# A change to a kernel

A Trainium2 kernel in raw Bass. Each change is traced through the code before it is run; then its result is given, and at the end why.

## The inputs

From the reference program:

~~~python
D_MODEL = 2048
BATCH = 1
SEQ = 256
DEPTH = 1
DEC_BATCH = 8
DEC_SEQ = 1
PAST_LEN = 2048
PAGE_SIZE = 128
HEAD_DIM = 128
N_HEADS = D_MODEL // HEAD_DIM
H_SB = N_HEADS // 2
H_FOX = N_HEADS - H_SB
D_SB = H_SB * HEAD_DIM
D_FOX = H_FOX * HEAD_DIM
D_IN = 3 * D_SB + 3 * D_FOX + H_FOX
SCALE = HEAD_DIM ** -0.5
Q_BLOCK = 128
N_GROUPS = 4
EXPERTS_PER_GROUP = 8
N_EXPERTS = N_GROUPS * EXPERTS_PER_GROUP
D_EXPERT = D_MODEL // 8
TOP_K_EXPERT = 2
RMS_EPS = 1e-6
kernel_name = "hymba_style_stickbreak_fox_hmoe_step"
_drawn_inputs = setup_inputs
def setup_inputs(seed: int = 0) -> dict:
    key = jax.random.key(seed)
    ks = jax.random.split(key, 24)
    n_pages = PAST_LEN // PAGE_SIZE
    n_used = DEC_BATCH * n_pages
    n_phys = n_used + max(1, n_used // 4)
    nrm = lambda k, shape, s=1.0: jax.random.normal(k, shape, jnp.float32) * s
    ds = D_MODEL ** -0.5
    page_table = jax.random.permutation(ks[0], n_phys)[:n_used].astype(jnp.int32).reshape(DEC_BATCH, n_pages)
    return {
        "x_prompt": nrm(ks[1], (BATCH, SEQ, D_MODEL)),
        "x_sample": nrm(ks[2], (DEC_BATCH, DEC_SEQ, D_MODEL)),
        "cache_sb_k": nrm(ks[3], (DEPTH, n_phys, PAGE_SIZE, H_SB, HEAD_DIM)),
        "cache_sb_v": nrm(ks[4], (DEPTH, n_phys, PAGE_SIZE, H_SB, HEAD_DIM)),
        "cache_fox_k": nrm(ks[5], (DEPTH, n_phys, PAGE_SIZE, H_FOX, HEAD_DIM)),
        "cache_fox_v": nrm(ks[6], (DEPTH, n_phys, PAGE_SIZE, H_FOX, HEAD_DIM)),
        "cache_fox_logf": jax.nn.log_sigmoid(3.0 + nrm(ks[7], (DEPTH, n_phys, PAGE_SIZE, H_FOX), 0.5)),
        "page_table": page_table,
        "norm_attn_g": 1.0 + nrm(ks[8], (DEPTH, D_MODEL), 0.02),
        "w_in": nrm(ks[9], (DEPTH, D_MODEL, D_IN), ds),
        "b_forget": 3.0 + nrm(ks[10], (DEPTH, H_FOX), 0.5),
        "g_sb_out": 1.0 + nrm(ks[11], (DEPTH, D_SB), 0.02),
        "g_fox_out": 1.0 + nrm(ks[12], (DEPTH, D_FOX), 0.02),
        "w_out": nrm(ks[13], (DEPTH, D_MODEL, D_MODEL), ds),
        "norm_ffn_g": 1.0 + nrm(ks[14], (DEPTH, D_MODEL), 0.02),
        "w_router_group": nrm(ks[15], (DEPTH, D_MODEL, N_GROUPS), ds),
        "b_router_group": nrm(ks[16], (DEPTH, N_GROUPS), 0.01),
        "w_router_expert": nrm(ks[17], (DEPTH, N_GROUPS, D_MODEL, EXPERTS_PER_GROUP), ds),
        "b_router_expert": nrm(ks[18], (DEPTH, N_GROUPS, EXPERTS_PER_GROUP), 0.01),
        "w_expert_gate": nrm(ks[19], (DEPTH, N_EXPERTS, D_MODEL, D_EXPERT), ds),
        "w_expert_up": nrm(ks[20], (DEPTH, N_EXPERTS, D_MODEL, D_EXPERT), ds),
        "w_expert_down": nrm(ks[21], (DEPTH, N_EXPERTS, D_EXPERT, D_MODEL), D_EXPERT ** -0.5),
        "norm_final_g": 1.0 + nrm(ks[22], (D_MODEL,), 0.02),
    }
def setup_inputs(seed=0):
    import zlib
    import numpy as np
    out = dict(_drawn_inputs(seed))
    spreads = {}
    factors = {'g_sb_out': 4.413,
     'b_router_group': 48.017,
     'norm_final_g': 7.909,
     'g_fox_out': 7.379,
     'norm_ffn_g': 3.379,
     'b_router_expert': 8.0}
    for name, (base, spread) in spreads.items():
        noise = np.random.default_rng([zlib.crc32(name.encode()), seed]).standard_normal(out[name].shape)
        drawn = base * np.exp(spread * noise) if base else spread * noise
        out[name] = __import__('jax').numpy.asarray(drawn.astype(out[name].dtype))
    for name, factor in factors.items():
        out[name] = (out[name] * factor).astype(out[name].dtype)
    return out
~~~

## The kernel

This version passes the check below. Parts that the changes do not touch are left out, as marked.

~~~python
import math
from contextlib import ExitStack
import concourse.bass as bass
from concourse import mybir
F32 = mybir.dt.float32
I32 = mybir.dt.int32
ALU = mybir.AluOpType
ACT = mybir.ActivationFunctionType
AX = mybir.AxisListType.X
P = 128
D = 2048
SEQ = 256
NB = 8
T = SEQ + NB
HD = 128
H = 8
KC = D // P
# ... lines 18 to 22 left out
NE = NG * EPG
FE = D // 8
SLOTS = 64
# ... lines 26 to 30 left out
TILES = [(0, P), (P, P), (SEQ, NB)]
# ... lines 32 to 36 left out
class Steps:
    def __init__(self, eng, sem):
        self.eng, self.sem, self.base, self.n = eng, sem, 0, 0
    def step(self, ins):
        self.n += 1
        ins.then_inc(self.sem, 1)
        self.eng.wait_ge(self.sem, self.base + self.n)
# ... lines 44 to 49 left out
def wait_past(eng, sem, value):
    if not isinstance(value, int) or value > 0:
        eng.wait_ge(sem, value)
# ... lines 53 to 74 left out
def score_page(dve, S, kring, qb, Z, p):
# ... lines 76 to 79 left out
    for g in range(2):
        for h in range(H):
            k = kring[:, u, g, h * HD:(h + 1) * HD]
            ins = dve.tensor_tensor_reduce(k, k, qb[:, (g * H + h) * HD:(g * H + h + 1) * HD], 1.0, 0.0,
                                           ALU.mult, ALU.add, Z[:, n % 2, g, h, t:t + 1])
    ins.then_inc(S["kused"], 1)
def broadcast_queries(pe, S, banks, lastq, qpart, n):
    for i in range(4):
        mm = pe.matmul(banks[i][:, :], lastq[:, n:n + 1].to_broadcast([P, P]), qpart[:, i * 512:(i + 1) * 512],
                       start=True, stop=True)
    mm.then_inc(S["bcast"], 1)
def copy_queries(nc, act, S, banks, qb, n):
    act.wait_ge(S["bcast"], n + 1)
    wait_past(act, S["kused"], PAGES * n)
    for i in range(4):
        nc.scalar.activation(qb[:, i * 512:(i + 1) * 512], banks[i][:, :], ACT.Copy).then_inc(S["qb"], 1)
# ... lines 96 to 98 left out
BEFORE = [Q_SLOT.count(i) for i in range(6)]
FIRST = [BEFORE[i] + (6 if i >= 4 else 2) for i in range(6)]
Q_HEADS = [0, 1, 2, 3, 8, 9, 10, 14, 15, 11, 12, 13]
HALF_POS = [i % 4 for i in range(20)] + [0, 1, 4, 5, 6, 7, 2, 3, 0, 1, 4, 5]
def load_expert(eng, a, ws, W, s, e):
    k = s
    if k % 3 == 2:
        dst = ws[:, s, :].rearrange("p (j d) -> p j d", j=2)
        src = a["w_expert_down"][0].rearrange("e (p j) d -> e p j d", p=P)[bass.ds(e, 1)].rearrange("a p j d -> (a p) j d")
    else:
        dst = ws[:, s, :]
# ... lines 110 to 115 stand in the diff
    eng.dma_start(ws[:, s, :].rearrange("p (c n) -> p c n", n=512),
                  w_out[:, 8 * r:8 * r + 8, q * 512:(q + 1) * 512]).then_inc(W[s], 16)
def hybrid_step(nc, a, outs, u_rows, y_rows):
    (y_prompt, y_sample, sbk_p, sbv_p, fxk_p, fxv_p, logf_p, sbk_s, sbv_s, fxk_s, fxv_s, logf_s) = outs
    ctx = ExitStack()
    with ctx:
        def sem(name):
            return nc.alloc_semaphore(name=name)
        def sb(name, shape, dt=F32, where=ctx):
            return where.enter_context(nc.sbuf_tensor(name, shape, dt))
        bank = [ctx.enter_context(nc.psum_tensor(f"bank{i}", [P, 512], F32)) for i in range(8)]
        ident = sb("ident", [P, P])
# ... lines 128 to 138 left out
        xT = sb("xT", [P, KC, T])
        xn = sb("xn", [P, KC, T])
        qo = sb("qo", [P, 2 * H, T])
# ... lines 142 to 148 left out
        pick_tok = xg[:, 1152:1152 + 4 * P].rearrange("p (i t s) -> p i t s", i=2, t=2)
        xgT = sb("xgT", [P, KC, P])
        dest = sb("dest", [P, BLOCKS], I32)
        gates = sb("gates", [P, 3, 2])
# ... lines 153 to 159 left out
        sqs = sb("sqs", [P, KC, NB])
        srs = sb("srs", [P, 2 * NB])
        ws = sb("ws", [P, 6, KC * 256])
        W = [sem(f"w_slot{i}") for i in range(6)]
# ... lines 164 to 174 left out
        S = {n: sem("b_" + n) for n in B_SEMS.split()}
        E = {n: sem("d_" + n) for n in "xg xgp xgT".split()}
# ... lines 177 to 200 left out
        ssq = sb("xsq", [P, 3], where=bctx)
        rms = sb("xrms", [P, 3], where=bctx)
# ... lines 203 to 214 left out
        class start:
            def sync(sp):
                def q_chunk(n):
                    c0 = (n // 4) * 3 * H * HD + (n % 4) * 256
                    sp.dma_start(chunk(n), w_in[:, :, c0:c0 + 256]).then_inc(W[Q_SLOT[n]], 16)
# ... lines 220 to 226 left out
                for t in (2, 0, 1):
                    lo, n = TILES[t]
                    src = a["x_prompt"][0, lo:lo + n] if t < 2 else a["x_sample"].rearrange("b s d -> (b s) d")
                    sp.dma_start(xrow[0:n, t, :], src).then_inc(A[f"x{t}"], 16)
# ... lines 231 to 239 left out
                sp.wait_ge(A["sq"], 1)
                q_chunk(4)
                sp.wait_ge(A["tp"], 9)
                sp.wait_ge(A["sq"], 3)
# ... lines 244 to 267 left out
                for p in range(PAGES, LEAD):
                    u = p % 4
                    last = max(i for i in range(2 * PAGES) if HALF_POS[i] // 2 == u)
                    if last < 2 * PAGES - 1:
                        sp.wait_ge(A["hused"], last + 1)
# ... lines 273 to 313 left out
            def scalar(act):
# ... lines 315 to 318 left out
                nc.scalar.activation(rms[:, :], ones[:, 0:3], ACT.Sqrt).then_inc(A["warm"], 1)
                for i, t in enumerate((2, 0, 1)):
                    n = TILES[t][1]
                    act.wait_ge(A[f"x{t}"], 16)
                    wait_past(act, A["sq"], i)
                    nc.scalar.activation(xn[0:n, 0:H, 0:SEQ], xrow[0:n, t, :].rearrange("p (a f) -> p a f", f=SEQ), ACT.Square,
                                         accum_out=ssq[0:n, t:t + 1]).then_inc(A["sq"], 1)
                act.wait_ge(A["ms"], 1)
                nc.scalar.activation(rms[:, :], rms[:, :], ACT.Sqrt).then_inc(A["sqrt"], 1)
                for k in range(2, 4):
                    act.wait_ge(A["tp"], 6 + k)
                    nc.scalar.activation(xT[:, 4 * k:4 * k + 4, P:SEQ], bank[4 + k][:, :].rearrange("p (a f) -> p a f", f=P),
                                         ACT.Copy).then_inc(A["teva"], 1)
# ... lines 332 to 336 left out
                def head(k):
                    act.wait_ge(A["q_done"], k + 1)
                    nc.scalar.activation(qo[:, Q_HEADS[k], :], bank[4 + k % 4][:, 0:T], ACT.Copy).then_inc(A["q_evac"], 1)
                def partial(i):
                    act.wait_ge(A["qp"], 2 * i + 2)
                    nc.scalar.activation(qpart[:, i * 512:(i + 1) * 512], bank[i][:, :], ACT.Copy).then_inc(A["qpc"], 1)
# ... lines 343 to 345 left out
                for i in range(2):
                    nc.scalar.activation(qb[:, i * 512:(i + 1) * 512], bank[i][:, :], ACT.Copy).then_inc(S["qb"], 1)
# ... lines 348 to 365 left out
                for i in range(2, 4):
                    nc.scalar.activation(qb[:, i * 512:(i + 1) * 512], bank[i][:, :], ACT.Copy).then_inc(S["qb"], 1)
# ... lines 368 to 375 left out
            def tensor(pe):
# ... lines 377 to 393 left out
                pe.transpose(bank[0][:, 0:48], grow[:, :], ident[0:48, 0:48]).then_inc(A["small"], 1)
# ... lines 395 to 413 left out
                def partial(n):
                    pe.wait_ge(W[Q_SLOT[n]], 32 if n in (5, 6, 7) else 16)
# ... lines 416 to 437 left out
                for half in range(2):
                    out = bank[2 + half]
                    pe.matmul(out[:, :], tri_gt[:, :], LFT[:, half * 512:(half + 1) * 512], start=True, stop=False,
                              skip_group_check=True)
# ... lines 442 to 491 left out
            def vector(dve):
# ... lines 493 to 497 left out
                def score_half(i):
# ... lines 499 to 501 left out
                    dve.wait_ge(A[f"kh{u}"], 16 * (1 + sum(HALF_POS[j] == u for j in range(i))))
                    for h in range(H):
                        k = khalf[:, u, h * HD:(h + 1) * HD]
                        ins = dve.tensor_tensor_reduce(k, k, qb[:, (g * H + h) * HD:(g * H + h + 1) * HD], 1.0, 0.0,
                                                       ALU.mult, ALU.add, Z[:, 0, g, h, t:t + 1])
                    if i < 2 * PAGES - 1:
                        ins.then_inc(A["hused"], 1)
                    else:
                        ins.then_inc(S["kused"], PAGES)
                dve.wait_ge(A["tp"], 1)
                dve.tensor_copy(xT[:, :, SEQ:T], bank[4][:, 0:KC * NB].rearrange("p (c n) -> p c n", n=NB)).then_inc(A["tev"], 1)
# ... lines 513 to 516 left out
                dve.wait_ge(A["sq"], 3)
                dve.tensor_scalar(rms[:, :], ssq[:, :], 1.0 / D, EPS, ALU.mult, ALU.add).then_inc(A["ms"], 1)
# ... lines 519 to 521 left out
                dve.wait_ge(A["sqrt"], 1)
                dve.reciprocal(rcol[:, :], rms[:, :]).then_inc(A["rc"], 1)
# ... lines 524 to 529 left out
                dve.tensor_copy(rstd[:, :], bank[1][:, 0:T]).then_inc(A["rbc"], 1)
# ... lines 531 to 549 left out
                dve.tensor_copy(fpart[:, :], bank[6][:, 0:T]).then_inc(A["fgc"], 1)
# ... lines 551 to 585 left out
        C = {n: sem("c_" + n) for n in C_SEMS.split()}
# ... lines 587 to 594 left out
        experts(nc, ctx, ws, W, a, ident, ones, iota, gcol, lastq, xT, xn, qo, xgT, in_slot, in_pair, pick_tmp, pick_tok, wr, br, bank, sem, E, dest, gates, extra,
                many, destc, drow, sqs, srs, y_prompt, y_sample, y_rows)
# ... lines 597 to 608 left out
PLACE = ROUTE + 11
OWN = STEPS - 13
G_FFN, G_GRP = 16, 32
ROUTE_BIG = 1.0e30
HALF = SLOTS // 2
def token_cols(qo, t, c):
    return qo[:, 8 * t + c // 2, c % 2 * P:(c % 2 + 1) * P]
class Carve:
    def __init__(self, buf):
        self.buf, self.at = buf, 0
    def __call__(self, *shape):
        n = math.prod(shape)
        view = self.buf[:, self.at:self.at + n]
        self.at += n
# ... lines 623 to 657 left out
def attention_and_route(nc, a, ident, ones, tri_ge, tri_lt, neg_sb, neg_fx, pick, lastq, seg, gcol, xT, xn, qo, lf, qpart,
# ... lines 659 to 663 left out
    with ctx:
        def sb(name, shape, dt=F32):
            return ctx.enter_context(nc.sbuf_tensor(name, shape, dt))
# ... lines 667 to 714 left out
        fin = [sb(f"fin{i}", [P, H * NB]) for i in range(6)]
# ... lines 716 to 722 left out
        def scores_read(eng, u):
# ... lines 724 to 726 left out
            eng.wait_ge(S["zf"] if g else S["t"], h + 1)
        def rest_read(eng, u):
# ... lines 729 to 731 left out
            eng.wait_ge(S["pT"] if g else S["t"], h + 1)
# ... lines 733 to 763 left out
        def _(pool):
# ... lines 765 to 769 left out
            pool.memset(gates[:, :, :], 0.0).then_inc(S["pad"], 1)
# ... lines 771 to 793 left out
            for n in range(2):
                own.step(pool.tensor_tensor(pick_tmp.rearrange("p t k s -> p (t k) s"), in_slot.rearrange("p t k s -> p (t k) s"),
                                            over(in_pair[:, :, :, n].rearrange("p t k -> p (t k)"), P), ALU.mult))
                pool.tensor_tensor(pick_tok[:, n, :, :], pick_tmp[:, :, 0, :], pick_tmp[:, :, 1, :], ALU.add).then_inc(E["xg"], 1)
                pool.wait_ge(E["xg"], n + 1)
        @block.tensor
        def _(pe):
# ... lines 801 to 827 left out
            def rows(src):
# ... lines 829 to 831 left out
            def prompt_head(u, piece, g, h):
                key, val = key_of(u), vT[u % 2]
                if piece == 0:
# ... lines 835 to 839 left out
                    if g == 0:
                        pe.matmul(z[:, 0:SEQ], key[:, 0:P], qo[:, h, 0:SEQ], start=True, stop=True)
                        pe.matmul(z[:, SEQ:384], key[:, P:SEQ], qo[:, h, P:SEQ], start=True, stop=True).then_inc(S["sbz"], 1)
# ... lines 843 to 853 left out
                elif piece == 2:
                    rest_read(pe, u - 1)
                    if g == 0:
                        pe.wait_ge(S["sp"], h + 1)
                        pe.matmul(bank[CB][:, 0:384], tri_ge[:, :], stay[:, :], start=True, stop=False, skip_group_check=True)
                        pe.matmul(bank[CB][:, P:SEQ], ones[:, :], stay[:, SEQ:384], start=False, stop=True,
                                  skip_group_check=True).then_inc(S["C"], 1)
# ... lines 861 to 903 left out
            def out_rows(o):
                j, half = divmod(o, 2)
# ... lines 906 to 1070 left out
        def _(act):
# ... lines 1072 to 1078 left out
            def projected(s):
# ... lines 1080 to 1086 left out
                last = 2 * (phi - 2) + 1 if i == 1 else 2 * (phi - 1) + i % 2
# ... lines 1088 to 1215 left out
        def _(dve):
# ... lines 1217 to 1261 left out
            def prompt_head(u, piece, g, h):
                def diag_op(buf, mask, op):
                    for lo in (0, SEQ):
                        ins = dve.tensor_tensor(buf[:, lo:lo + P], buf[:, lo:lo + P], mask[:, :], op)
# ... lines 1266 to 1268 left out
                if piece == 0:
                    if g:
# ... lines 1271 to 1274 left out
                        dve.tensor_reduce(nmax[:, 1:2], zf[:, P:384], AX, ALU.max, negate=True).then_inc(S["zf"], 1)
# ... lines 1276 to 1278 left out
                    if g:
                        dve.tensor_tensor(QK[:, h, :], qo[:, H + h, SEQ:T], key_of(u)[:, SEQ:T], ALU.mult).then_inc(S["own_kv"], 1)
                        dve.wait_ge(S["evac"], 4 * (u // 2) + u % 2 + 7)
                        dve.tensor_copy(VN[:, h, :], vT[u % 2][:, SEQ:T]).then_inc(S["own_kv"], 1)
# ... lines 1283 to 1398 left out
            def sample_out():
                qs, xs = qo[:, :, SEQ:T], xs_pc[:, :, :].rearrange("p n c -> p c n")
                tt(sqs[:, :, :], qs, qs, ALU.mult)
                dve.tensor_reduce(sred[:, :].rearrange("p (g n) -> p g n", g=2), sqs[:, :, :].rearrange("p (g h) n -> p g n h", g=2),
                                  AX, ALU.add).then_inc(C["sfox"], 1)
# ... lines 1404 to 1416 left out
                dve.tensor_reduce(sred[:, 0:NB], sqs[:, :, :].rearrange("p c n -> p n c"), AX, ALU.add).then_inc(C["sres"], 1)
# ... lines 1418 to 1420 left out
                dve.tensor_scalar(srs[:, 0:NB], bank[2][:, 16:16 + NB], 1.0 / D, EPS, ALU.mult, ALU.add).then_inc(C["sms2"], 1)
# ... lines 1422 to 1434 left out
            dve.tensor_reduce(mxp[:, :], by_head(zx[:, :]), AX, ALU.max).then_inc(S["mx"], 1)
            dve.wait_ge(S["mxT"], 1)
            own.step(dve.tensor_reduce(m8[:, :], bank[CH][0:H, 0:P], AX, ALU.max))
            dve.tensor_scalar(diag[:, :], ident[0:H, 0:H], m8[:, 0:1], None, ALU.mult).then_inc(S["diag"], 1)
# ... lines 1439 to 1450 left out
            for s in range(STEPS):
# ... lines 1452 to 1480 left out
                if s == ROUTE - 2:
                    dve.wait_ge(C["ss2"], 1)
                    dve.tensor_scalar(rst[:, 0, :], bank[5][:, 0:SEQ], 1.0 / D, EPS, ALU.mult, ALU.add).then_inc(C["ms2"], 1)
                    dve.wait_ge(C["sqrt2"], 1)
                    own.step(dve.reciprocal(rstd[:, 0, :], rst[:, 0, :]))
                    dve.tensor_tensor(fold[:, :], ident[:, 0:NG + NE], ident[:, 64:64 + NG + NE], ALU.add).then_inc(C["lpc"], 1)
# ... lines 1487 to 1504 left out
                if s == OWN:
# ... lines 1506 to 1515 left out
                    own.step(dve.reciprocal(rec[:, :], den[:, :]))
# ... lines 1517 to 1521 left out
            own.step(dve.tensor_tensor(qo[:, H:2 * H, SEQ:T], hb(num), hb(rec), ALU.mult))
            sample_out()
        bstack.close()
def experts(nc, ctx, ws, W, a, ident, ones, iota, gcol, lastq, xT, xn, qo, xgT, in_slot, in_pair, pick_tmp, pick_tok, wr, br, bank, sem, E, dest, gates, extra,
            many, destc, drow, sqs, srs, y_prompt, y_sample, y_rows):
    def sb(name, shape, dt=F32, where=ctx):
# ... lines 1528 to 1533 stand in the diff
    gf_s = sb("gf_s", [P, P])
    g_s = sb("g_s", [P, 2])
    h_s = sb("h_s", [P, P])
    x_s = sb("x_s", [P, NB, KC])
    y_s = sb("y_s", [P, 2, P])
# ... lines 1539 to 1545 stand in the diff
                              (("lg", NG + NE), ("re", NE), ("tmp", NE), ("oh0", NE), ("oh1", NE)))
    rg, gsel, r2 = (sb(f"s_{n}", [M, 1, k], where=dctx) for n, k in (("rg", NG), ("gsel", NG), ("r2", 5)))
    gmx, top0, top1 = (sb(f"s_{n}", [M, 1], where=dctx) for n in ("gmx", "top0", "top1"))
    eid = sb("s_eid", [M, 1, 2], where=dctx)
    gu = [sb(f"gu{k}", [P, 256], where=dctx) for k in range(2)]
    si = [sb(f"si{k}", [P, 2, SLOTS], where=dctx) for k in range(2)]
    hT = [sb(f"hT{k}", [P, 2, SLOTS], where=dctx) for k in range(2)]
    ys = [sb(f"ys{k}", [P, 1024], where=dctx) for k in range(2)]
    pad = sb("pad", [1, 8], where=dctx)
    E = {**E, **{n: sem("d_" + n) for n in (
        "sel gu0 gu1 guc0 guc1 t0 t1 si0 si1 h0 h1 y0 y1 yc0 yc1 yst0 yst1 pad gf sf sun sl slc sr2 sr2e dst dve").split()}}
# ... lines 1557 to 1563 stand in the diff
        with eng.If(in_use(eng, 0) > 0):
            with eng.Fori(EXP_PAIRS, PAIRS) as n:
                with eng.If(in_use(eng, 2 * (n - EXP_PAIRS)) > 0):
                    pair(n)
    with nc.Block() as block:
        @block.sync
# ... lines 1570 to 1579 stand in the diff
                    for k in range(3 * blk_, 3 * blk_ + 3):
                        free(k, n)
                        load_expert(sp, a, ws, W, k, e)
# ... lines 1583 to 1600 stand in the diff
            def tokens(n):
                pool.tensor_tensor(pick_tmp.rearrange("p t k s -> p (t k) s"), in_slot.rearrange("p t k s -> p (t k) s"),
                                   over(in_pair[:, :, :, n].rearrange("p t k -> p (t k)"), P), ALU.mult).then_inc(E["sel"], 1)
                pool.wait_ge(E["sel"], n - 1)
                wait_past(pool, E["xgp"], 4 * n - 4)
                pool.tensor_tensor(pick_tok[:, n % 2, :, :], pick_tmp[:, :, 0, :], pick_tmp[:, :, 1, :], ALU.add).then_inc(E["xg"], 1)
                pool.wait_ge(E["xg"], n + 1)
            def scatter(n, k, rows):
                pool.indirect_dma_start(y_half, bass.IndirectOffsetOnAxis(ap=dest[0:rows, 2 * n + k:2 * n + k + 1], axis=0),
                                        ys[k][0:rows, :], None,
                                        bounds_check=4 * T - 1, oob_is_err=False).then_inc(E[f"yst{k}"], 16)
            def store(n):
                for k in range(2):
# ... lines 1614 to 1617 left out
                    with pool.Else():
                        scatter(n, k, SLOTS)
# ... lines 1620 to 1634 left out
            for k in range(2):
                pool.wait_ge(E[f"yst{k}"], 16 * EXP_PAIRS)
            pool.memset(pad[:, 0:1], 0.0).then_inc(E["pad"], 1)
            for n in range(EXP_PAIRS, PAIRS):
                with pool.If(used[n - EXP_PAIRS] > 0):
# ... lines 1640 to 1643 left out
                    pool.memset(pad[:, n - EXP_PAIRS + 1:n - EXP_PAIRS + 2], 0.0).then_inc(E["pad"], 1)
            pool.memset(pad[:, 7:8], 0.0).then_inc(F["all"], 1)
        @block.tensor
        def _(pe):
            def tokens(n, stored, i):
                pe.wait_ge(E["xg"], n + 1)
                wait_past(pe, E["yc0"], 2 * stored)
                wait_past(pe, E["yc1"], 2 * stored)
                for k in range(4):
                    for c in range(4):
                        for t in range(2):
# ... lines 1655 to 1665 stand in the diff
                    mm = pe.matmul(bank[2 * k][SLOTS:P, 0:256], lhs, ws[:, wu, c * 256:(c + 1) * 256],
                                   start=(c == 0), stop=(c == KC - 1))
                mm.then_inc(E[f"gu{k}"], 1)
            def turn_over(k, n):
                pe.wait_ge(E[f"guc{k}"], n + 1)
                for j in range(2):
                    mm = pe.transpose(bank[2 * k + 1][:, j * P:(j + 1) * P], gu[k][:, :].rearrange("s (p j) -> s j p", j=2)[:, j, :],
                                  ident[:, :])
                mm.then_inc(E[f"t{k}"], 1)
            def down(k, n):
                wd = 3 * k + 2
                pe.wait_ge(W[wd], 16 * (n + FIRST[wd]))
                pe.wait_ge(E[f"h{k}"], n + 1)
                for dc in range(2):
                    for j in range(2):
                        for q in range(4):
                            h0, d0 = q // 2 * HALF, j * D + q % 2 * 1024 + dc * 512
                            mm = pe.matmul(bank[4 + 2 * k + dc][q * HALF:(q + 1) * HALF, :], hT[k][:, j, h0:h0 + HALF],
                                           ws[:, wd, d0:d0 + 512], start=(j == 0), stop=(j == 1))
# ... lines 1685 to 1690 left out
            def sample_logits():
                pe.wait_ge(E["sun"], 1)
                for c in range(KC):
                    for r0 in (0, HALF):
                        mm = pe.matmul(bank[3][r0:r0 + NB, P:P + NG + NE], xn[:, c, SEQ:T], wr[:, c, 0:NG + NE],
                                       start=(c == 0), stop=(c == KC - 1))
                mm.then_inc(E["sl"], 1)
            def sample_rest():
                pe.wait_ge(E["yc0"], 2 * EXP_PAIRS - 2)
                pe.wait_ge(E["dst"], 1)
                pe.wait_ge(F["sel"], 1)
                pe.transpose(bank[4][:, 0:P], x_s[:, :, :].rearrange("p n c -> p (n c)"), ident[:, :])
                pe.matmul(bank[4][:, P:P + 2], spread[:, :], gates[0:NB, 2, :], start=True, stop=True).then_inc(F["hs"], 1)
            def pair(n, ahead, first=False, last=False, i=0):
                pe.wait_ge(E["xgT"], 4 * n + 4)
                gate_up(0, n)
                if last:
# ... lines 1708 to 1714 stand in the diff
                if ahead:
                    tokens(n + 1, n, i)
                if first:
                    pe.wait_ge(E["slc"], 3)
# ... lines 1719 to 1721 left out
                if last:
# ... lines 1723 to 1726 left out
            with pe.Fori(0, EXP_PAIRS // 2 - 1) as m:
                for i in range(2):
                    pair(2 * m + 1 + i, True, i=i)
            pair(EXP_PAIRS - 1, False, last=True)
            with pe.If(in_use(pe, 0) > 0):
                for n in range(EXP_PAIRS, PAIRS):
# ... lines 1733 to 1747 stand in the diff
            def tokens(n):
                wait_past(act, E["gu1"], n)
                for k in range(4):
                    act.wait_ge(E["xgp"], 4 * n + k + 1)
                    nc.scalar.activation(xgT[:, 4 * k:4 * k + 4, :].rearrange("p c (b s) -> p c b s", b=2)[:, :, :, NB:SLOTS],
                                         bank[4 + k][:, :].rearrange("p (c b s) -> p c b s", c=4, b=2)[:, :, :, NB:SLOTS],
                                         ACT.Copy).then_inc(E["xgT"], 1)
            def silu(k, n):
# ... lines 1756 to 1758 left out
                nc.scalar.activation(si[k][:, :, :], gv[:, :, 0:SLOTS], ACT.Silu).then_inc(E[f"si{k}"], 1)
            def pair(n, ahead, last=False):
                if last:
                    act.wait_ge(F["hs"], 1)
                    nc.scalar.activation(h_s[:, :], bank[4][:, 0:P], ACT.Copy).then_inc(F["hsc"], 1)
                    nc.scalar.activation(g_s[:, :], bank[4][:, P:P + 2], ACT.Copy).then_inc(F["hsc"], 1)
# ... lines 1765 to 1770 left out
                for i in range(2):
                    nc.scalar.activation(ys[1][:, i * 512:(i + 1) * 512], bank[6 + i][:, :], ACT.Copy).then_inc(E["yc1"], 1)
# ... lines 1773 to 1775 left out
            act.dma_start(gf[:, :], a["norm_final_g"].rearrange("(a d) -> a d", a=1).to_broadcast([P, D])).then_inc(E["gf"], 16)
            gsrc = a["norm_final_g"].rearrange("(o c d) -> o c d", o=1, d=P)
            for n in range(NB):
                act.dma_start(gf_s[n * KC:(n + 1) * KC, :], gsrc.rearrange("o c d -> (o c) d")).then_inc(F["gfs"], 16)
            act.wait_ge(E["sr2"], 1)
            nc.scalar.activation(r2[:, :, :], r2[:, :, :], ACT.Exp).then_inc(E["sr2e"], 1)
            pair(0, True)
            with act.Fori(1, EXP_PAIRS - 1) as n:
# ... lines 1784 to 1799 stand in the diff
            def sample_norm():
                xs, un = xT[:, :, SEQ:T], xn[:, :, SEQ:T]
                dve.wait_ge(E["sf"], 1)
                own.step(dve.tensor_tensor(xs, xs, bank[3][:, 0:P].rearrange("p (c n) -> p c n", n=NB), ALU.add))
                own.step(dve.tensor_copy(x_s[:, :, :], xs.rearrange("p c n -> p n c")))
                own.step(dve.tensor_tensor(sqs[:, :, :], xs, over(gcol[:, G_FFN:G_FFN + KC], NB), ALU.mult))
                to_all = srs[:, 0:NB].rearrange("p (o n) -> p o n", o=1).to_broadcast([P, KC, NB])
                dve.tensor_tensor(un, sqs[:, :, :], to_all, ALU.mult).then_inc(E["sun"], 1)
            def sample_route():
# ... lines 1809 to 1812 left out
                def red(out, x, op):
                    own.step(dve.tensor_reduce(out, x, AX, op))
# ... lines 1815 to 1835 left out
                dve.tensor_tensor(gates[0:M, 2:3, 1], gates[0:M, 2:3, 0], r2[:, :, NG], ALU.mult).then_inc(E["dst"], 1)
            def pair(n, first=False):
# ... lines 1838 to 1843 left out
                for k in range(2):
# ... lines 1845 to 1847 left out
                    dve.tensor_tensor(hT[k][:, :, :], si[k][:, :, :], uv[:, :, SLOTS:P], ALU.mult).then_inc(E[f"h{k}"], 1)
# ... lines 1849 to 1851 left out
                    dve.tensor_copy(ys[0][:, i * 512:(i + 1) * 512], bank[4 + i][:, :]).then_inc(E["yc0"], 1)
            pair(0, True)
            with dve.Fori(1, EXP_PAIRS) as n:
# ... lines 1855 to 1903 stand in the diff
        "b_router_group", "w_router_expert", "b_router_expert", "w_expert_gate", "w_expert_up", "w_expert_down",
        "norm_final_g"]
_KV_P, _KV_S = (1, 1, SEQ, H, HD), (1, NB, 1, H, HD)
_OUTS = [(1, SEQ, D), (NB, 1, D), _KV_P, _KV_P, _KV_P, _KV_P, (1, 1, SEQ, H), _KV_S, _KV_S, _KV_S, _KV_S, (1, NB, 1, H)]
def kernel(**inputs):
# ... lines 1909 to 1918 left out
    outs = [nc.dram_tensor(f"out_{i}", shape, F32, kind="ExternalOutput").ap() for i, shape in enumerate(_OUTS)]
    u_rows = nc.dram_tensor("u_rows", (T, D), F32).ap()
    y_rows = nc.dram_tensor("y_rows", (2 * T, D), F32).ap()
# ... lines 1922 to 1924 left out
~~~

## The check

Each version is built for the chip and then run in the instruction-level simulator with its race detector on. The run must end, and the outputs must be finite and agree with the reference within bounds. A version can fail by a data race, a semaphore race, a deadlock, NaN or inf, wrong values, a read of memory that it has not written, or a refusal by the build. The simulator fills memory that was never written with NaN and refuses most reads of bytes that still belong to an earlier tile.

## Change 1, to the kernel above

~~~diff
--- before.py
+++ after.py
@@ -110,6 +110,11 @@
         w = a["w_expert_gate" if k % 3 == 0 else "w_expert_up"][0].rearrange("e (p c) f -> e p (c f)", p=P)
         src = w[bass.ds(e, 1)].rearrange("a p f -> (a p) f")
     eng.dma_start(dst, src).then_inc(W[s], 16)
+def load_up_halves(eng, a, ws, first_half, W, s, e):
+    w = a["w_expert_up"][0].rearrange("e (p c) f -> e p (c f)", p=P)
+    for i, landed in enumerate((first_half, W[s])):
+        cols = slice(i * KC * 128, (i + 1) * KC * 128)
+        eng.dma_start(ws[:, s, cols], w[e, :, cols]).then_inc(landed, 16)
 def load_out(eng, a, ws, W, j, s):
     w_out = a["w_out"][0].rearrange("(c p) n -> p c n", p=P)
     q, r = divmod(j, 2)
@@ -1528,6 +1533,7 @@
         return where.enter_context(nc.sbuf_tensor(name, shape, dt))
     gf = sb("gf", [P, D])
     ssq = sb("ssq", [P, 3])
+    sqp = sb("sqp", [P, 2, 4])
     rms = sb("rms", [P, 3])
     spread = sb("spread", [NB, P])
     same = sb("same", [P, P])
@@ -1539,7 +1545,11 @@
     rows = ws[:, :, :].rearrange("p s (a d) -> p (s a) d", d=D)
     hr = rows[:, 0:2, :]
     yr = rows[:, 3:7, :].rearrange("p (t k) d -> p t k d", k=2)
+    hg = rows[:, 7:9, :]
     junk = rows[:, 9, :]
+    junk2 = rows[:, 11, :]
+    gf_sq = rows[:, 10, 2 * P:3 * P]
+    dg = rows[:, 10, 0:2 * P].rearrange("p (k s) -> p k s", k=2)
     dctx = ExitStack()
     M = HALF + NB
     lg, re_, tmp, oh0, oh1 = (sb(f"s_{n}", [M, 1, k], where=dctx) for n, k in
@@ -1557,7 +1567,7 @@
     y_half = y_rows.rearrange("r (c d) -> (r c) d", c=2)
     EXP_PAIRS = NE // 2
     F = {n: sem("e_" + n) for n in ("sel hs hsc hp half all gs0 gs1 g00 g01 g10 g11 sums sum0 sum1 sqs sq0 sq1 mss tot ms0 ms1 "
-                                    "sqrts sqrt0 sqrt1 outs out0 out1 st dve gfs pool").split()}
+                                    "sqrts sqrt0 sqrt1 outs out0 out1 st dve gfs pool uh dg h1 hg0 hg1 rs out1b").split()}
     def in_use(eng, i):
         return eng.value_load(extra[0:1, 1, bass.ds(i, 1)], min_val=0, max_val=1)
     def extra_pairs(eng, pair):
@@ -1570,10 +1580,16 @@
         def _(sp):
             def free(k, n):
                 sp.wait_ge(E[f"gu{k // 3}"] if k % 3 < 2 else E[f"y{k // 3}"], n)
-            with sp.Fori(1, EXP_PAIRS) as n:
+            with sp.Fori(1, EXP_PAIRS - 1) as n:
                 for k in (0, 1, 3, 4, 2, 5):
                     free(k, n)
                     load_expert(sp, a, ws, W, k, 2 * n + k // 3)
+            for k in (0, 1, 3, 4, 2, 5):
+                free(k, EXP_PAIRS - 1)
+                if k == 4:
+                    load_up_halves(sp, a, ws, F["uh"], W, k, NE - 1)
+                else:
+                    load_expert(sp, a, ws, W, k, 2 * (EXP_PAIRS - 1) + k // 3)
             def pair(n):
                 for blk_ in range(2):
                     e = sp.value_load(extra[0:1, 0, bass.ds((n - EXP_PAIRS) * 2 + blk_, 1)], min_val=0, max_val=NE - 1)
@@ -1583,18 +1599,13 @@
             extra_pairs(sp, pair)
             sp.wait_ge(F["all"], 1)
             for k in range(2):
-                sp.dma_start(y_s[:, k, :], y_rows[k * T + SEQ:(k + 1) * T, :].rearrange("n (c d) -> (n c) d", d=P)).then_inc(F[f"gs{k}"], 16)
-            for t in range(2):
-                for k in range(2):
-                    sp.dma_start(yr[:, t, k, :], y_rows[k * T + t * P:k * T + (t + 1) * P, :]).then_inc(F[f"g{t}{k}"], 16)
+                sp.dma_start(yr[:, 0, k, :], y_rows[k * T:k * T + P, :]).then_inc(F[f"g0{k}"], 16)
             sp.wait_ge(F["outs"], 1)
             sp.dma_start(y_sample.rearrange("b s (c d) -> (b s c) d", d=P), h_s[:, :]).then_inc(F["st"], 16)
             sp.wait_ge(F["out0"], 1)
             sp.dma_start(y_prompt[0, 0:P], hr[:, 0, :]).then_inc(F["st"], 16)
-            for i in range(2):
-                col = slice(i * 1024, (i + 1) * 1024)
-                sp.wait_ge(F["out1"], i + 1)
-                sp.dma_start(y_prompt[0, P:SEQ, col], hr[:, 1, col]).then_inc(F["st"], 16)
+            sp.wait_ge(F["out1"], 1)
+            sp.dma_start(y_prompt[0, P:SEQ, 0:1024], hr[:, 1, 0:1024]).then_inc(F["st"], 16)
             sp.wait_ge(F["st"], 64)
         @block.gpsimd
         def _(pool):
@@ -1655,11 +1666,16 @@
                             mm = pe.matmul(bank[4 + k][:, c * P:(c + 1) * P], token_cols(qo, t, 4 * k + c), pick_tok[:, i, t, :],
                                            start=(t == 0), stop=(t == 1))
                     mm.then_inc(E["xgp"], 1)
-            def gate_up(k, n):
+            def gate_up(k, n, halves=False):
                 wg, wu = 3 * k, 3 * k + 1
                 pe.wait_ge(W[wg], 16 * (n + FIRST[wg]))
-                pe.wait_ge(W[wu], 16 * (n + FIRST[wu]))
+                if halves:
+                    pe.wait_ge(F["uh"], 16)
+                else:
+                    pe.wait_ge(W[wu], 16 * (n + FIRST[wu]))
                 for c in range(KC):
+                    if halves and c == KC // 2:
+                        pe.wait_ge(W[wu], 16 * (n + FIRST[wu]))
                     lhs = xgT[:, c, k * SLOTS:(k + 1) * SLOTS]
                     pe.matmul(bank[2 * k][0:SLOTS, 0:256], lhs, ws[:, wg, c * 256:(c + 1) * 256],
                               start=(c == 0), stop=(c == KC - 1))
@@ -1708,7 +1724,7 @@
                     sample_rest()
                 if first:
                     sample_rows()
-                gate_up(1, n)
+                gate_up(1, n, halves=last)
                 if first:
                     sample_logits()
                 turn_over(0, n)
@@ -1733,15 +1749,27 @@
                     with pe.If(in_use(pe, 2 * (n - EXP_PAIRS)) > 0):
                         tokens(n, n, n % 2)
                         pair(n, False)
-            for i in range(8):
-                t, k = divmod(i, 4)
-                if i == 4:
-                    pe.wait_ge(F["all"], 1)
+            def weigh(k):
+                pe.wait_ge(F[f"g1{k}"], 16)
+                for q in range(4):
+                    mm = pe.matmul(bank[4 + q][:, :], dg[:, k, :], yr[:, 1, k, q * 512:(q + 1) * 512],
+                                   start=False, stop=(k == 1), skip_group_check=True)
+                    if k == 1:
+                        mm.then_inc(F["h1"], 1)
+            for k in range(4):
                 for c in range(4):
-                    mm = pe.transpose(bank[i][:, c * P:(c + 1) * P], xT[:, 4 * k + c, t * P:(t + 1) * P], ident[:, :])
+                    mm = pe.transpose(bank[k][:, c * P:(c + 1) * P], xT[:, 4 * k + c, 0:P], ident[:, :])
                 mm.then_inc(F["hp"], 1)
+            pe.wait_ge(F["all"], 1)
+            for k in range(4):
+                for c in range(4):
+                    pe.matmul(bank[4 + k][:, c * P:(c + 1) * P], xT[:, 4 * k + c, P:2 * P], ident[:, :],
+                              start=(c == 0), stop=False, skip_group_check=True)
+            pe.wait_ge(F["dg"], 2)
+            weigh(0)
+            weigh(1)
             pe.wait_ge(F["sqs"], 1)
-            pe.wait_ge(F["half"], 4)
+            pe.wait_ge(F["half"], 1)
             pe.matmul(bank[0][:, 0:1], same[:, :], ssq[:, 2:3], start=True, stop=True).then_inc(F["tot"], 1)
         @block.scalar
         def _(act):
@@ -1784,16 +1812,42 @@
                 pair(n, True)
             pair(EXP_PAIRS - 1, False, True)
             extra_pairs(act, lone_pair)
+            act.wait_ge(F["all"], 1)
+            for k in range(2):
+                act.dma_start(yr[:, 1, k, :], y_rows[k * T + P:k * T + SEQ, :]).then_inc(F[f"g1{k}"], 16)
+            for k in range(2):
+                act.dma_start(y_s[:, k, :], y_rows[k * T + SEQ:(k + 1) * T, :].rearrange("n (c d) -> (n c) d", d=P)).then_inc(F[f"gs{k}"], 16)
+            def squares(t, i):
+                if t == 0:
+                    act.wait_ge(F["sum0"], i + 1)
+                    src, out = hr[:, 0, i * 1024:(i + 1) * 1024], junk[:, i * 1024:(i + 1) * 1024]
+                else:
+                    act.wait_ge(F["h1"], i + 1)
+                    src, out = bank[4 + i][:, :], junk2[:, i * 512:(i + 1) * 512]
+                nc.scalar.activation(out, src, ACT.Square, accum_out=sqp[:, t, i:i + 1]).then_inc(F[f"sq{t}"], 1)
+            def root(t):
+                act.wait_ge(F[f"ms{t}"], 1)
+                nc.scalar.activation(rms[:, t:t + 1], rms[:, t:t + 1], ACT.Sqrt).then_inc(F[f"sqrt{t}"], 1)
+            def scaled(t, lo):
+                act.wait_ge(F[f"hg{t}"], 4 if t else 2)
+                act.wait_ge(F["rs"], t + 1)
+                nc.scalar.activation(hr[:, t, lo:D], hg[:, t, lo:D], ACT.Copy, scale=ssq[:, t:t + 1]).then_inc(F[f"out{t}b" if t else "out0"], 1)
+            for i in range(2):
+                squares(0, i)
             act.wait_ge(F["sums"], 1)
-            nc.scalar.activation(junk[:, 0:P], h_s[:, :], ACT.Square, accum_out=ssq[:, 2:3]).then_inc(F["sqs"], 1)
+            nc.scalar.activation(gf_sq[:, :], h_s[:, :], ACT.Square, accum_out=ssq[:, 2:3]).then_inc(F["sqs"], 1)
+            squares(1, 0)
+            root(0)
+            for i in range(1, 3):
+                squares(1, i)
             act.wait_ge(F["mss"], 1)
             nc.scalar.activation(rms[:, 2:3], rms[:, 2:3], ACT.Sqrt).then_inc(F["sqrts"], 1)
-            for t in range(2):
-                act.wait_ge(F[f"sum{t}"], 1)
-                act.wait_ge(F["sq0" if t else "sqs"], 1)
-                nc.scalar.activation(junk[:, :], hr[:, t, :], ACT.Square, accum_out=ssq[:, t:t + 1]).then_inc(F[f"sq{t}"], 1)
-                act.wait_ge(F[f"ms{t}"], 1)
-                nc.scalar.activation(rms[:, t:t + 1], rms[:, t:t + 1], ACT.Sqrt).then_inc(F[f"sqrt{t}"], 1)
+            squares(1, 3)
+            scaled(0, 0)
+            root(1)
+            scaled(1, 1024)
+            act.wait_ge(F["out1b"], 1)
+            act.dma_start(y_prompt[0, P:SEQ, 1024:D], hr[:, 1, 1024:D]).then_inc(F["st"], 16)
         @block.vector
         def _(dve):
             own = Steps(dve, E["dve"])
@@ -1855,49 +1909,70 @@
                 pair(n)
             extra_pairs(dve, pair)
             fin = Steps(dve, F["dve"])
-            def first_sum(t):
-                dve.wait_ge(F[f"g{t}0"], 16)
+            def first_sum():
+                dve.wait_ge(F["g00"], 16)
                 for k in range(4):
-                    dve.wait_ge(F["hp"], 4 * t + k + 1)
+                    dve.wait_ge(F["hp"], k + 1)
                     col = slice(k * 512, (k + 1) * 512)
-                    dve.scalar_tensor_tensor(out=hr[:, t, col], in0=yr[:, t, 0, col], scalar=gates[:, t, 0:1],
-                                             in1=bank[4 * t + k][:, :], op0=ALU.mult, op1=ALU.add).then_inc(F["half"], 1)
-            def second_sum(t):
-                dve.wait_ge(F["half"], 4 * t + 4)
-                dve.wait_ge(F[f"g{t}1"], 16)
-                dve.scalar_tensor_tensor(out=hr[:, t, :], in0=yr[:, t, 1, :], scalar=gates[:, t, 1:2],
-                                         in1=hr[:, t, :], op0=ALU.mult, op1=ALU.add).then_inc(F[f"sum{t}"], 1)
-            def norm(t):
-                dve.wait_ge(F[f"sq{t}"], 1)
+                    dve.scalar_tensor_tensor(out=hr[:, 0, col], in0=yr[:, 0, 0, col], scalar=gates[:, 0, 0:1],
+                                             in1=bank[k][:, :], op0=ALU.mult, op1=ALU.add).then_inc(F["half"], 1)
+            def second_sum():
+                dve.wait_ge(F["half"], 4)
+                dve.wait_ge(F["g01"], 16)
+                for i in range(2):
+                    col = slice(i * 1024, (i + 1) * 1024)
+                    dve.scalar_tensor_tensor(out=hr[:, 0, col], in0=yr[:, 0, 1, col], scalar=gates[:, 0, 1:2],
+                                             in1=hr[:, 0, col], op0=ALU.mult, op1=ALU.add).then_inc(F["sum0"], 1)
+            def first_gain(i):
+                dve.wait_ge(F["sum0"], i + 1)
+                col = slice(i * 1024, (i + 1) * 1024)
+                dve.tensor_tensor(hg[:, 0, col], hr[:, 0, col], gf[:, col], ALU.mult).then_inc(F["hg0"], 1)
+            def second_gain(q):
+                dve.wait_ge(F["h1"], q + 1)
+                col = slice(q * 512, (q + 1) * 512)
+                dve.tensor_tensor(hg[:, 1, col], bank[4 + q][:, :], gf[:, col], ALU.mult).then_inc(F["hg1"], 1)
+            def mean(t, parts):
+                dve.wait_ge(F[f"sq{t}"], parts)
+                fin.step(dve.tensor_reduce(ssq[:, t:t + 1], sqp[:, t, 0:parts], AX, ALU.add))
                 dve.tensor_scalar(rms[:, t:t + 1], ssq[:, t:t + 1], 1.0 / D, EPS, ALU.mult, ALU.add).then_inc(F[f"ms{t}"], 1)
+            def inverse(t):
                 dve.wait_ge(F[f"sqrt{t}"], 1)
-                fin.step(dve.reciprocal(ssq[:, t:t + 1], rms[:, t:t + 1]))
-                dve.wait_ge(E["gf"], 16)
-                for i in range(t + 1):
-                    col = slice(i * D // (t + 1), (i + 1) * D // (t + 1))
-                    dve.scalar_tensor_tensor(out=hr[:, t, col], in0=hr[:, t, col], scalar=ssq[:, t:t + 1],
-                                             in1=gf[:, col], op0=ALU.mult, op1=ALU.mult).then_inc(F[f"out{t}"], 1)
+                dve.reciprocal(ssq[:, t:t + 1], rms[:, t:t + 1]).then_inc(F["rs"], 1)
+            dve.wait_ge(F["all"], 1)
+            for k in range(2):
+                dve.tensor_scalar(dg[:, k, :], ident[:, :], gates[:, 1, k:k + 1], None, ALU.mult).then_inc(F["dg"], 1)
             dve.wait_ge(F["hsc"], 2)
+            first_sum()
+            second_sum()
             for k in range(2):
                 dve.wait_ge(F[f"gs{k}"], 16)
-                dve.scalar_tensor_tensor(out=h_s[:, :], in0=y_s[:, k, :], scalar=g_s[:, k:k + 1], in1=h_s[:, :],
-                                         op0=ALU.mult, op1=ALU.add).then_inc(F["sums" if k else "dve"], 1)
+                ins = dve.scalar_tensor_tensor(out=h_s[:, :], in0=y_s[:, k, :], scalar=g_s[:, k:k + 1], in1=h_s[:, :],
+                                               op0=ALU.mult, op1=ALU.add)
                 if k == 0:
-                    fin.n += 1
-                    dve.wait_ge(F["dve"], fin.n)
-            first_sum(0)
-            second_sum(0)
+                    fin.step(ins)
+                else:
+                    ins.then_inc(F["sums"], 1)
+            dve.wait_ge(E["gf"], 16)
+            first_gain(0)
+            mean(0, 2)
+            first_gain(1)
+            inverse(0)
+            second_gain(0)
             dve.wait_ge(F["tot"], 1)
             dve.tensor_scalar(rms[:, 2:3], bank[0][:, 0:1], 1.0 / D, EPS, ALU.mult, ALU.add).then_inc(F["mss"], 1)
-            first_sum(1)
+            for q in range(1, 3):
+                second_gain(q)
             dve.wait_ge(F["sqrts"], 1)
             fin.step(dve.reciprocal(ssq[:, 2:3], rms[:, 2:3]))
             dve.wait_ge(F["gfs"], 16 * NB)
             dve.scalar_tensor_tensor(out=h_s[:, :], in0=h_s[:, :], scalar=ssq[:, 2:3], in1=gf_s[:, :],
                                      op0=ALU.mult, op1=ALU.mult).then_inc(F["outs"], 1)
-            second_sum(1)
-            norm(0)
-            norm(1)
+            mean(1, 4)
+            second_gain(3)
+            inverse(1)
+            dve.wait_ge(F["rs"], 2)
+            dve.wait_ge(F["hg1"], 4)
+            dve.tensor_scalar(hr[:, 1, 0:1024], hg[:, 1, 0:1024], ssq[:, 1:2], None, ALU.mult).then_inc(F["out1"], 1)
     dctx.close()
 _INS = ["x_prompt", "x_sample", "cache_sb_k", "cache_sb_v", "cache_fox_k", "cache_fox_v", "cache_fox_logf",
         "norm_attn_g", "w_in", "b_forget", "g_sb_out", "g_fox_out", "w_out", "norm_ffn_g", "w_router_group",
~~~

### Trace

1. Hunks in order.
- `load_up_halves`: two DMAs into `ws[:, s, cols]`, on `F["uh"]` and `W[s]`.
- `sqp` [P,2,4] is added.
- New views of `ws`: `hg` rows 7-8, `junk2` row 11, `gf_sq` and `dg` in row 10.
- Eight new names in `F`.
- SP: the load loop loses its last trip, which is unrolled; g1/gs loads and the last quarter store leave SP.
- PE: `gate_up(..., halves)`; token tile 1 goes to banks 4-7, with `weigh` accumulating.
- ACT: g1/gs loads, `squares`, `root`, `scaled`, and one store.
- DVE: `dg`, gains, `mean`, `inverse`, and a new order.

2. Expert loads. `sp.Fori(1, EXP_PAIRS - 1)` covers n = 1..14, and the unrolled trip is n = 15 with experts 30 and 31. Slot 4 gives k % 3 = 1, the up weight, and `NE - 1` = 31 = 2*15+1. Each half is 16*128 = 2048 columns, which is chunks 0..7 and 8..15 of 256. `free(4, 15)` waits gu1 >= 15 before either DMA, so pair 14 has finished reading slot 4.

3. Does `W[4]` still count right? Only the second half adds 16 to it, as the whole load did, so the wait `16 * (15 + FIRST[4])` keeps its number, and extra pairs too. The first half has its own `uh`, waited at 16 before c = 0; c = 8 waits `W[4]`. Two DMAs can finish in any order, and each half is guarded by its own semaphore. Only `pair(EXP_PAIRS - 1, False, last=True)` uses halves. That closes the split.

4. Overlays. `ws` is 6 slots of 4096, so 12 rows of 2048. `hr` = 0-1, `yr` = 3-6, `hg` = 7-8, `junk` = 9, row 10 holds `dg` (0:256) and `gf_sq` (256:384), `junk2` = 11. They are disjoint. Slot 5 (rows 10-11) was last read by `down(1, n)`. The DVE write of `dg` follows `dve.wait_ge(F["all"], 1)`, and ACT has the same wait before its writes. Pool raises `all` after waiting for the `yst` scatters; the scatter's inputs are the evacuations of the down products (the scatter's own wait is among omitted lines). `hr` and `hg` writes follow DVE's `all` wait.

5. DRAM reads moved to ACT. Both loops of `act.dma_start(yr[:, 1, k, :]...)` and `y_s` stand after `act.wait_ge(F["all"], 1)`, so they keep the order SP had. Consumers wait `g1k` at 16 on PE and `gsk` at 16 on DVE.

6. PE tail. Banks 0-3 get tile 0 transposes, each raising `hp`, to 4. After `all`, banks 4-7 get `matmul(xT chunk, ident)`, the transposed chunk. Only c = 0 has `start`. The Trainium skill's PSUM page says the first flag clears the bits of the whole bank over the written quadrants, so c = 1..3 overwrite clear columns and set their bits. Then `weigh(0)` and `weigh(1)` with `start=False` add diag(gate_k) times `yr[:, 1, k]`. The result is x + g0*y0 + g1*y1, the former sum. Operands come from SBUF, output is 512 fp32, one bank.

7. Could bank 4 still be read by the sample copies or by the `ys` copies? Those feed the last scatter, and `all` comes after it on in-order ACT and DVE. The new matmuls in 4-7 wait for `all`.

8. `h1` rises once per q in `weigh(1)`: h1 >= q+1 means bank 4+q is final, since matmuls complete in order. The `half` wait fell from 4 to 1: DVE's k = 0 op is the only reader of bank 0, and it is the first increment, so `tot` may overwrite bank 0.

9. Deadlock trace. DVE: `dg` (2), hsc, first_sum, second_sum (sum0 = 2), gs0/gs1, sums. ACT: squares(0,0), (0,1), sums, sqs, squares(1,0) needing h1 >= 1. PE reaches h1 with only `dg` and g1k. DVE `mean(0, 2)` has sq0 = 2, ACT `root(0)` has ms0, DVE `inverse(0)` has sqrt0. PE's `tot` needs sqs and half. DVE gives mss, then gains 1 and 2, then waits sqrts; ACT does squares(1,1), (1,2) and the sample root, then squares(1,3), so sq1 = 4. DVE `mean(1, 4)` proceeds; ACT `scaled(0, 0)` needs hg0 = 2 and rs = 1, both past; `root(1)` and `inverse(1)` follow. No cycle.

10. Banks shared by two readers. Squares (ACT) and second_gain (DVE) read the same banks 4-7. Bank 4: squares(1,0) precedes root(0) on ACT, and DVE's gain(0) follows `inverse(0)`, which waits sqrt0; ordered. Bank 7: gain(3) follows `mean(1, 4)`, which waits sq1 = 4; ordered. Banks 5 and 6: does anything order squares(1,1), (1,2) against gains 1, 2? DVE waits only `tot` and h1, and ACT waits mss after both squares. Nothing does. The PSUM page says two reading engines on one bank and quadrant collide on the chip.

11. Estimated overlap for those banks. From sqrt0, ACT reads bank 5 for about 0.6 us, then bank 6. DVE first does a reciprocal, bank 4's 512 elements (about 0.66 us) and the mss op, then bank 5. DVE therefore trails ACT by about one bank. Both accesses are reads, so no value depends on their order. It remains an exposure if the detector treats unordered reads as a bank conflict.

12. In-place and scalar hazards. `scaled(0, 0)` overwrites `hr[:, 0]` after hg0 = 2, so both gains have read it; ACT's own squares are covered by sq0 and ms0. `scaled(1, 1024)` and DVE's final op write disjoint halves of `hr[:, 1]` after hg1 = 4 and rs = 2. `ssq[:, t]`: mean writes with `fin.step`, inverse overwrites after sqrt_t, the readers wait rs. `h_s` is rescaled after `tot`, hence after sqs. `sqp` partials are read at sq0 = 2 and sq1 = 4, all written.

13. Semaphore totals. `st`: sample, tile 0, first half of tile 1, ACT's second half: 4*16 = 64. `fin` counts 1 to 4 on `F["dve"]`. `out1` is raised once and waited at 1; `out1b` exists in the list. All new names exist. The total number of semaphores depends on omitted lists.

14. Legality and values. Each DVE instruction has at most one PSUM input; the [P,1] scale for the Copy activation is a pointer scale, which ScalarE takes. `dg` uses `gates[:, 1, k:k + 1]`, as before. Normalisation is (h*gf)*rstd instead of (h*rstd)*gf, differing only by rounding.

15. Weighing: no certain fault was found. The riskiest new access is ACT and DVE both reading banks 5 and 6, which no line orders; they are reads only and staggered in time. The riskiest write, PE into banks 4-7, is closed by `pe.wait_ge(F["all"], 1)`. The forecast is a pass, with a bank conflict as the main alternative.

Verdict before the run: it passes the check (chance of passing: 80 in 100).

### Result

The version failed with a data race.

~~~text
PsumBankConflict: PSUM bank conflict (core 0): DVE READ(bank5) and the earlier Activation READ(bank5) both use PSUM bank 5, partitions 0-31, and nothing orders them: the earlier instruction is Activation instruction #480 and engine DVE is only synchronized with Activation instructions through #479.
Prior Instruction I-14331 : ACT Activation wait:S[e_h1]>=2 out=[dt.float32@ws_set+23040:[[24576, 128], [1, 512]], dt.float32@sqp_set+5:[[8, 128], [1, 1]]] in=[dt.float32@bank5_set:[[512, 128], [1, 512]], 0, 1, 0] func=ActivationFunctionType.Square  update:S[e_sq1]++1
Current Instruction I-14572 : DVE TensorTensor wait:S[e_h1]>=2 out=[dt.float32@ws_set+16896:[[24576, 128], [1, 512]]] in=[dt.float32@bank5_set:[[512, 128], [1, 512]], dt.float32@gf_set+512:[[2048, 128], [1, 512]]] op=AluOpType.mult  update:S[e_hg1]++1
~~~

## Trying a fix

Step 10 found it: DVE TensorTensor I-14572, `second_gain(1)`, and Activation #480, `squares(1, 1)`, read bank 5 behind only `e_h1` >= 2; DVE knows ACT through #479, `root(0)`. Bank 6 shares the slip. Each gain must wait for its bank's square, counted by `sq1`.

~~~diff
--- before.py
+++ after.py
@@ -1930,4 +1930,5 @@
             def second_gain(q):
                 dve.wait_ge(F["h1"], q + 1)
+                dve.wait_ge(F["sq1"], q + 1)
                 col = slice(q * 512, (q + 1) * 512)
                 dve.tensor_tensor(hg[:, 1, col], bank[4 + q][:, :], gf[:, col], ALU.mult).then_inc(F["hg1"], 1)
~~~

`sq1` rises once per square, in bank order, so q + 1 orders ACT's read of bank 4 + q before DVE's for all four banks. Squares 1 and 2 need only `h1` and `ms0`, which `mean(0, 2)` raises earlier, and both precede ACT's wait for `mss`, so no cycle forms. No semaphore or space is added. What remains is a fault hidden behind the first, in the overlays or in omitted lines. Chance of passing: 88 in 100.

The patched version passed the check.

The run confirms that the pair of reads named in the message is now ordered; the patched version was not run on a chip. The patch cures the fault and keeps the whole change. It fixes the order on each of these banks: ACT's square first, then DVE's gain. For banks 4 and 7 the new wait repeats an order already there, and the `h1` wait becomes redundant. No other printed place needs mending.

## Why change 1 failed

The deciding rule comes from the Trainium skill's PSUM page: two engines on one bank and quadrant must be ordered, reads against reads included. Before the change DVE alone read these banks in the tail, in `first_sum(1)`, and ACT squared the sum from `hr` in SBUF.

A chip would be exposed: the page measures ScalarE-read with VectorE-read collisions as an error with mostly wrong data when the accesses overlap. Whether these two overlap on silicon was not measured.

The trace in hindsight. Step 10 found the exact place and wrote "Nothing does", citing the collision rule. Step 11 then discounted it: "Both accesses are reads, so no value depends on their order", with a timing estimate that DVE trails by about one bank. Both grounds fail. The PSUM page counts reads against reads as collisions with wrong data, and an estimated stagger is not an ordering. Step 15 should have made this the finding instead of forecasting a pass.

Step 10's closures of banks 4 and 7 hold. Step 1 miscounts: the diff adds seven names to `F` (`uh dg h1 hg0 hg1 rs out1b`), not eight. Step 7 gives a wrong reason for the sample copies: they fill `h_s` and `g_s`, which feed no scatter, and are covered because ACT issues them before the `ys[1]` copies that do.

To carry over. When a change lets two engines access the same PSUM bank and quadrant, even if both only read, check for every bank that a wait, direct or through a chain of waits, puts one access after the completion of the other. A shared wait on the matmul's semaphore, or an estimated gap in time, does not order two readers against each other.
